# A change to a kernel

A Trainium2 kernel in raw Bass. Each change is traced through the code before it is run; then its result is given, and at the end why.

## The inputs

From the reference program:

~~~python
D_MODEL = 1024
BATCH = 1
SEQ = 512
DEPTH = 2
DEC_BATCH = 1
DEC_SEQ = 256
PAST_LEN = 128
GRID_W = 64
HEAD_DIM = 64
D_MIX = D_MODEL
A_HEADS = 4
A_DIM = A_HEADS * HEAD_DIM
A_LORA_W = 32
A_LORA_A = 32
A_LORA_G = 64
B_HEADS = 8
B_DIM = B_HEADS * HEAD_DIM
NA_KH_MAX = 8
NA_KW = 16
C_DIM = D_MIX - A_DIM - B_DIM
C_GROUPS = C_DIM // HEAD_DIM
HY_ORDER = 2
HY_BANDS = 16
HY_EMB = 1 + 2 * HY_BANDS
HY_FF = 64
HY_FAST_DECAY_PCT = 0.3
HY_SLOW_DECAY_PCT = 1.5
HY_TARGET = 1e-2
D_FF = 2816
NORM_EPS = 1e-5
GN_EPS = 64e-5
A_COLS = 3 * A_DIM + 2 * A_LORA_W + 2 * A_LORA_A + A_LORA_G
B_COLS = 3 * B_DIM
C_COLS = (HY_ORDER + 1) * C_DIM
N_PROJ = A_COLS + B_COLS + C_COLS
kernel_name = 'hybrid_bidir_rwkv7_natten2d_hyena_encoder'
~~~

The reference program's inputs, by name, type and shape:

~~~text
x_prompt: float32 [1, 512, 1024]
x_sample: float32 [1, 256, 1024]
norm_ffn1: float32 [2, 1024]
ffn1_w_in: float32 [2, 1024, 5632]
ffn1_w_out: float32 [2, 2816, 1024]
norm_mix: float32 [2, 1024]
w_in: float32 [2, 1024, 3264]
rwkv_mu: float32 [2, 960]
rwkv_w0: float32 [2, 2, 256]
rwkv_w_up: float32 [2, 2, 32, 256]
rwkv_a0: float32 [2, 2, 256]
rwkv_a_up: float32 [2, 2, 32, 256]
rwkv_g_up: float32 [2, 64, 256]
rwkv_k_k: float32 [2, 256]
rwkv_k_a: float32 [2, 256]
rwkv_r_k: float32 [2, 4, 64]
rwkv_ln_g: float32 [2, 256]
rwkv_ln_b: float32 [2, 256]
na_rpb: float32 [2, 8, 15, 31]
na_out_norm: float32 [2, 512]
hy_conv_w: float32 [2, 3, 768]
hy_conv_b: float32 [2, 768]
hy_ff_w1: float32 [2, 33, 64]
hy_ff_b1: float32 [2, 64]
hy_ff_w2: float32 [2, 64, 64]
hy_ff_b2: float32 [2, 64]
hy_ff_w3: float32 [2, 64, 1024]
hy_sin_freq: float32 [2, 64]
hy_bias: float32 [2, 2, 256]
hy_out_norm: float32 [2, 256]
w_out: float32 [2, 1024, 1024]
norm_ffn2: float32 [2, 1024]
ffn2_w_in: float32 [2, 1024, 5632]
ffn2_w_out: float32 [2, 2816, 1024]
final_norm: float32 [1024]
~~~

## The kernel

This version passes the check below. Parts that the changes do not touch are left out, as marked.

~~~python
from contextlib import ExitStack
import numpy as np
import concourse.bass as bass
from concourse import mybir
F32 = mybir.dt.float32
F32R = mybir.dt.float32r
BF16 = mybir.dt.bfloat16
ACT = mybir.ActivationFunctionType
ALU = mybir.AluOpType
AX = mybir.AxisListType
P = 128
LAYERS = 2
D = 1024
KT = D // P
SEQ, DEC = 512, 256
T = SEQ + DEC
# ... lines 17 to 20 left out
HD = 64
GRID = 64
A_DIM, B_DIM, C_DIM = 256, 512, 256
A_TILES, C_TILES, QK_TILES, V_TILES = 8, 6, 8, 4
PROJ_TILES = A_TILES + C_TILES + QK_TILES + V_TILES
OUT_TILES = D // P
FF_BLOCKS = [(0, 8), (8, 8), (16, 6)]
FF_USES = 2 * FT + len(FF_BLOCKS) * OUT_TILES
RAWS, SPLITS = 3, 4
USES = FF_USES + PROJ_TILES + OUT_TILES + FF_USES
CH = 64
CHUNKS = T // CH
HB = CHUNKS // 2
NORM_EPS, GN_EPS = 1e-5, 64e-5
DECAY_SCALE = -float(np.exp(-0.5))
TWO_PI_HI = 6.28125
TWO_PI_LO = float(2 * np.pi - 6.28125)
# ... lines 38 to 43 stand in the diff
         ("hy_ff_b1", 1), ("hy_ff_b2", 1), ("hy_sin_freq", 1), ("final_norm", 8)]
POFF = {}
NPAR = 0
# ... lines 47 to 60 stand in the diff
    COFF[_name] = NCONST
    NCONST += _n
LOW_D, LOW_O, UP_D, UP_O, LOW_S, UP_S, LOW_I, UP_I = range(8)
HCOLS = [("cos", 2048), ("sin", 2048), ("decay", 1536), ("z", 768), ("altrow", 512)]
HWCOLS = [("w1", 64), ("w2", 64), ("w3", 1024), ("skip", 512)]
HWOFF = {"w1": 0, "w2": 64, "w3": 128, "skip": 1152}
# ... lines 67 to 72 left out
class Events:
    def __init__(self, sem, keys):
        self.sem, self.count, self.sent = sem, {k: i + 1 for i, k in enumerate(keys)}, 0
        assert len(self.count) == len(keys)
    def at(self, *key):
        return self.sem, self.count[key]
    def inc(self, *key):
# ... lines 80 to 86 stand in the diff
        ctx.enter_context(nc.sbuf_tensor("fence", [P, 212000], mybir.dt.uint8))
        class Region:
            def __init__(self, at, end):
                self.at, self.end = (at + 31) // 32 * 32, end
# ... lines 91 to 95 left out
        LIMIT = 229368
        TILE = 4 * T
# ... lines 98 to 104 left out
        small = fix("small", [P, NSMALL])
        cst = fix("cst", [P, NCONST])
        Z = fix.at
        Z_SPLIT = Z + 2 * KT * TILE
        Z_MIXED = Z_SPLIT + 2 * SPLITS * 4 * KT * P
        Z_AFTER = Z_MIXED + OUT_TILES * TILE
# ... lines 111 to 117 left out
        top = Region(LIMIT - 2 * TILE - 64, LIMIT)
# ... lines 119 to 123 left out
        mixed = nc.alloc_sbuf_tensor_at("mixed", [P, OUT_TILES, T], F32, offset=Z_MIXED)
# ... lines 125 to 160 left out
        Mb, X = Mb_X[:, :, 0, :], Mb_X[:, :, 1, :]
        btok, Mrb = btok_Mrb[:, :, 0, :], btok_Mrb[:, :, 1, :]
        beta, kap = Nb, Na
        R = rb("R", [P, CHUNKS, 2, CH])
        Q = [rb("Q0", [P, HB, 2, CH]), Q1_]
        aft = Region(Z_AFTER, LIMIT)
        conv = aft("conv", [P, C_TILES, T])
# ... lines 168 to 184 stand in the diff
        ksin = hy("ksin", [P, 6, 512])
        kcos = hy("kcos", [P, 6, 512])
        altrow = hy("altrow", [1, 512])
        knyq = hy("knyq", [1, 2, 512])
# ... lines 189 to 203 left out
        LAG = 3
        ps = ctx.enter_context(nc.psum_tensor("ps", [P, 8, 512], F32))
        s_const, s_x, s_par = sem("const_loaded"), sem("x_loaded"), sem("par_loaded")
        s_hz, s_hy = sem("filter_inputs_loaded"), sem("hyena_tables_loaded")
        s_wa = [sem(f"w_tile_loaded{i}") for i in range(RAWS)]
        s_whi, s_w = sem("w_high_ready"), sem("w_split_ready")
        s_sq, s_acc, s_sum, s_root = sem("norm_squares"), sem("norm_squares_added"), sem("norm_sums"), sem("norm_root")
        s_ht, s_hhi, s_h = sem("h_tile_normed"), sem("h_high_ready"), sem("h_split_ready")
        s_gu, s_silu, s_mul, s_ahi, s_act = (sem(n) for n in (
            "gate_up_ready", "silu_done", "gated", "act_high_ready", "act_split_ready"))
        s_mhi, s_m, s_fin = sem("mixed_high_ready"), sem("mixed_split_ready"), sem("final_ready")
        s_fo, s_xup = sem("out_product_ready"), sem("x_updated")
# ... lines 216 to 224 stand in the diff
        L = range(LAYERS)
        DI = [(d, i) for d in range(2) for i in range(2)]
        BATCH = 11
        def layer_keys(fn):
            return [(l,) + k for l in L for k in fn()]
        def k_rp():
# ... lines 231 to 233 left out
            for d in range(2):
                out += [("sample", d, 0), ("lora", d, 0)]
# ... lines 236 to 244 left out
        def k_ra():
            out = [("kroot", i) for i in range(2)] + [("tanh",)]
            exps = lambda d, i: [(n, d, i) for n in ("expE", "expL", "expN")]
# ... lines 248 to 303 left out
        rp, ra_, rv = (Events(sem(n), layer_keys(k)) for n, k in
                       (("rwkv_products", k_rp), ("rwkv_activated", k_ra), ("rwkv_vector", k_rv)))
        hp, ha, hv = (Events(sem(n), layer_keys(k)) for n, k in
# ... lines 307 to 310 left out
        def cs(name, p0=0, p1=P):
            return cst[p0:p1, COFF[name]:COFF[name] + dict(CCOLS)[name]]
# ... lines 313 to 317 left out
        def bank(b, n=512):
            return ps[:, b, 0:n]
        def units(b):
            return ps[:, b, 0:HALF].rearrange("p (c t) -> p c t", t=CH)
        def wide_units(b):
            return ps[:, b:b + 2, 0:HALF].rearrange("p b (c a t) -> p b c a t", a=2, t=CH)
        def mask3(m):
            o = COFF["masks"] + CH * m
            return cst[:, o:o + CH].unsqueeze(1).unsqueeze(1).broadcast_to([P, 2, HB // 2, CH])
        def half_cols(t, i, f):
            return t[:, i, f * HB:(f + 1) * HB, :]
        BLOCKS = [(slice(0, CH), 0), (slice(CH, P), 1)]
        def table(tab, kt, ft):
# ... lines 331 to 336 stand in the diff
                out.append((8 + s if d == 0 else 11 - s, 1))
            return out
        def x_count(l, part):
            return 112 * l + {0: 0, 2: 48, 1: 64}[part]
        def use_base(l, part):
            return USES * l + [0, FF_USES, FF_USES + PROJ_TILES, FF_USES + PROJ_TILES + OUT_TILES][part]
        def ffn_tile(u):
            for b, (j0, nj) in enumerate(FF_BLOCKS):
# ... lines 345 to 376 left out
        def _(sp):
            sp.dma_start(x[:, :, :], xT).then_inc(s_x, 16)
            sp.dma_start(cst[:, :], const_d).then_inc(s_const, 16)
            def load_tile(n):
                if n >= RAWS:
                    sp.wait_ge(s_w, n - RAWS + 1)
                k = tile_k(n) * P
                sp.dma_start(wring[:, n % RAWS, :, :].rearrange("p k m -> p (k m)")[:, 0:k],
                             wa[n // USES, n % USES][:, 0:k]).then_inc(s_wa[n % RAWS], 16)
            for l in L:
                if l:
                    sp.wait_ge(s_h, 8 * 4 * l)
                sp.dma_start(par[:, :], par_d[l]).then_inc(s_par, 16)
                sp.dma_start(small[:, :], small_d[l]).then_inc(s_par, 16)
                for u in range(FF_USES + 3):
                    load_tile(USES * l + u)
                sp.wait_ge(s_xup, x_count(l, 0) + 48)
                sp.dma_start(outT, x[:, :, :]).then_inc(s_spill, 16)
                for u in range(FF_USES + 3, FF_USES + A_TILES + RAWS):
                    load_tile(USES * l + u)
                sp.wait_ge(s_spill, 16 * (l + 1))
                sp.wait_ge(*rv.at(l, "b", 1, 1, BATCH - 1, 1))
# ... lines 399 to 404 stand in the diff
                    flat = t[:, :, :].rearrange("p a b -> p (a b)") if len(t.shape) == 3 else t[:, :]
                    sp.dma_start(flat, hy_d[:, HOFF[n]:HOFF[n] + dict(HCOLS)[n]]).then_inc(loaded, 16)
                sp.dma_start(altrow[:, :], hy_d[0:1, HOFF["altrow"]:HOFF["altrow"] + 512]).then_inc(s_hy, 16)
                for u in range(FF_USES + PROJ_TILES + RAWS, USES):
                    load_tile(USES * l + u)
            sp.wait_ge(s_fin, 1)
            sp.dma_start(outT, hout[:, :, :]).then_inc(s_out, 16)
            sp.wait_ge(s_out, 16)
        @block.gpsimd
        def _(pool):
            for l in L:
# ... lines 416 to 421 left out
                pool.wait_ge(s_pj, 28 * l + 2 * A_TILES)
# ... lines 423 to 425 left out
        def _(pe):
            norms = [0]
            gns = [0]
            def mm(out, lhsT, rhs, start=True, stop=True):
                return pe.matmul(out, lhsT, rhs, start=start, stop=stop)
# ... lines 431 to 434 left out
            def norm():
                pe.wait_ge(s_acc, 7 * (norms[0] + 1))
                for f in range(2):
                    mm(bank(6 + f, HALF), cs("ones"), rstd[:, f * HALF:(f + 1) * HALF]).then_inc(s_sum, 1)
# ... lines 439 to 507 left out
            def batch(l, d, i, s, f):
                c0, o = f * HB, 4 * f
# ... lines 510 to 557 left out
            def lora(l, d, i):
                wr, arow = slice(32 * d, 32 * d + 32), slice(64 + 32 * d, 96 + 32 * d)
                lo = SOFF["lora"] + P * i
                mm(ps[:, 7, 0:DEC], small[wr, lo:lo + P], pa[wr, 6, SEQ:T]).then_inc(*rp.inc(l, "sample", d, i))
# ... lines 562 to 564 left out
                mm(ps[:, 7, DEC:2 * DEC], small[arow, lo:lo + P], pa[arow, 6, SEQ:T]).then_inc(*rp.inc(l, "lora", d, i))
            def rwkv(l):
                blk = cs("blk")
                for i in range(2):
# ... lines 569 to 572 left out
                    for f in range(2):
                        for c in range(HB):
                            for hd in range(2):
                                r = slice(64 * hd, 64 * hd + 64)
                                t0 = (f * HB + c) * CH
# ... lines 578 to 581 left out
                for d in range(2):
# ... lines 583 to 606 left out
                    for i in range(2):
                        for f in range(2):
                            c0 = f * HB
# ... lines 610 to 625 left out
                for i in range(2):
                    pe.wait_ge(*rv.at(l, "rk", i))
                    for s, (t0, tn) in enumerate(SEGS):
                        mm(bank(s, tn), blk, tmp[:, 0, t0:t0 + tn])
                        lo = SOFF["g_up"] + P * i
# ... lines 631 to 640 left out
            def filters(l):
# ... lines 642 to 644 left out
                mm(bank(2), cs("ones", 0, 1), hwt[0:1, HWOFF["skip"]:HWOFF["skip"] + 512]).then_inc(*hp.inc(l, "f1"))
# ... lines 646 to 648 left out
                m.then_inc(*hp.inc(l, "f2"))
                pe.wait_ge(*ha.at(l, "s2"))
                def taps(p):
                    if p > 1:
                        pe.wait_ge(*hv.at(l, "win", p - 2))
                    for dr in range(2):
                        lo = HWOFF["w3"] + 512 * dr
                        m = mm(bank(4 * (p % 2) + dr), h1[0:64, P * p:P * p + P], hwt[0:64, lo:lo + 512])
                    m.then_inc(*hp.inc(l, "f3", p))
                taps(0)
                for p in range(6):
# ... lines 660 to 664 left out
                    mm(bank(6 + s), cs("ones"), ab[:, :], False, k == (3 if s == 0 else 1)).then_inc(*hp.inc(l, "fabs", p))
                pe.wait_ge(*hv.at(l, "eo", 5))
                pe.wait_ge(s_hy, 48 * (l + 1))
                for ft in range(6):
# ... lines 669 to 679 left out
                    m.then_inc(*hp.inc(l, "kern", ft))
            def hyena(l):
                for g in range(6):
# ... lines 683 to 686 left out
                    m.then_inc(*hp.inc(l, "tr", g))
                for o in range(2):
                    if o == 0:
                        pe.wait_ge(*hv.at(l, "tr", 5))
                    src = vt if o == 0 else zt
                    for ft in range(6):
# ... lines 693 to 702 left out
                        m.then_inc(*hp.inc(l, "dft", o, ft))
                    pe.wait_ge(*hv.at(l, "dft", o, 5))
                    if o == 0:
                        for tt in range(6):
                            if tt >= 2:
                                pe.wait_ge(*hv.at(l, "inv", 0, tt - 2))
# ... lines 709 to 713 left out
                            mm(out, altrow[0:1, 0:P], xnyq[0:1, s, :], False, True).then_inc(*hp.inc(l, "inv", 0, tt))
                        pe.wait_ge(*hv.at(l, "inv", 0, 5))
                    else:
                        for i in range(2):
                            if i:
                                pe.wait_ge(*hv.at(l, "inv", 1, 0))
                            for s, (t0, tn) in enumerate(SEGS):
                                kts = 4 if s == 0 else 2
                                out = bank(4 + s, tn)
                                for kt in range(kts):
                                    for tab, y in ((hcos, yc), (hsin, ys)):
                                        rhs = tab[:, kt, :] if s == 0 else tab[:, kt, 0:512:2]
                                        mm(out, y[:, 4 * s + kt, P * i:P * i + P], rhs, kt == 0 and tab is hcos, False)
                                m = mm(out, xnyq[0:1, s, P * i:P * i + P], altrow[0:1, 0:tn], False, True)
                            m.then_inc(*hp.inc(l, "inv", 1, i))
# ... lines 729 to 779 stand in the diff
                for i in range(QK_TILES):
                    w = tile_in(use_base(l, 1) + A_TILES + C_TILES + i)
                    if i >= 2:
                        pe.wait_ge(s_qkc, 14 * l + i - 1)
                    for s, (t0, tn) in enumerate(SEGS):
                        for c in range(KT):
                            m = mm3(bank(2 * (i % 2) + s, tn), w_k(w, c), h_k(c, slice(t0, t0 + tn)), c == 0, c == KT - 1)
                    m.then_inc(s_qk, 1)
                pe.wait_ge(s_qkc, 14 * l + 8)
                assert SPLITS == V_TILES
                for i in range(V_TILES):
                    tile_in(use_base(l, 1) + A_TILES + C_TILES + QK_TILES + i)
                for tt in range(6):
                    if tt >= 2:
                        pe.wait_ge(s_qkc, 14 * l + 8 + tt - 1)
# ... lines 795 to 798 left out
                pe.wait_ge(s_qkc, 14 * (l + 1))
# ... lines 800 to 834 left out
        def _(sa):
            A = sa.activation
# ... lines 837 to 851 left out
            def split_to(n):
                while split[0] <= min(n, LAYERS * USES - 1):
                    t = split[0]
                    sa.wait_ge(s_wa[t % RAWS], 16 * (t // RAWS + 1))
                    if t >= SPLITS:
                        sa.wait_ge(*tile_used(t - SPLITS))
                    k = tile_k(t)
                    sa.copy(wh[:, t % SPLITS, 0:k, :], wring[:, t % RAWS, 0:k, :]).then_inc(s_whi, 1)
                    split[0] += 1
            def square(m, ready):
# ... lines 862 to 865 left out
                A(sqb[:, m % 2, :], x[:, m, :], ACT.Square).then_inc(s_sq, 1)
            hmade = [0]
            def high_h():
                for c in range(KT):
                    n = KT * hmade[0] + c
                    sa.wait_ge(s_ht, n + 1)
                    sa.copy(hh[:, c, :], sqb[:, c % 2, :]).then_inc(s_hhi, 1)
# ... lines 873 to 878 left out
            def ffn(l, f, cap):
                n = use_base(l, 3 if f else 0)
                for b, (j0, nj) in enumerate(FF_BLOCKS):
                    for j in range(j0, j0 + nj):
                        split_to(min(n + 3, cap))
                        n += 2
                        for hf_ in range(2):
# ... lines 886 to 889 left out
                            A(silu[:, u % 2, :], bank(2 * (u % 2), HALF), ACT.Silu).then_inc(s_silu, 1)
# ... lines 891 to 893 left out
                            sa.copy(ah[:, j - j0, hf_ * HALF:(hf_ + 1) * HALF], gated[:, u % 2, :]).then_inc(s_ahi, 1)
# ... lines 895 to 900 left out
            def copy_raw(l, i, bufs, cap):
                pi = 14 * l + i
                split_to(min(use_base(l, 1) + i + 2, cap))
                for s, (t0, tn) in enumerate(SEGS):
# ... lines 905 to 907 left out
                    sa.copy(bufs[pi % 2][:, 1 + t0 + s:1 + t0 + s + tn], bank(2 * (pi % 2) + s, tn)).then_inc(s_raw, 1)
            def sigmoids(l, d, i):
                sa.wait_ge(*rp.at(l, "lora", d, i))
# ... lines 911 to 916 left out
                A(tmp[:, 1, SEQ:T], ps[:, 7, DEC:2 * DEC], ACT.Sigmoid, bias=a0).then_inc(*ra_.inc(l, "sig", d, i))
            def exps(l, d, i):
                use_log_exp()
                sa.wait_ge(*rv.at(l, "cum", d, i))
                A(tmp[:, 0, :], tmp[:, 0, :], ACT.Exp).then_inc(*ra_.inc(l, "expE", d, i))
                A(tmp[:, 3, :], tmp[:, 2, :], ACT.Exp).then_inc(*ra_.inc(l, "expL", d, i))
                A(tmp[:, 2, :], tmp[:, 2, :], ACT.Exp, scale=-1.0).then_inc(*ra_.inc(l, "expN", d, i))
            def batch(l, d, i, s, f):
# ... lines 925 to 954 left out
                elif s == 5:
                    sa.wait_ge(*rv.at(l, "first", d, i, 5, f))
# ... lines 957 to 964 left out
                elif s == 9:
                    sa.wait_ge(*rv.at(l, "first", d, i, 9, f))
# ... lines 967 to 970 left out
            def rwkv(l):
# ... lines 972 to 977 left out
                A(pa[0:64, 6, :], pa[0:64, 6, :], ACT.Tanh).then_inc(*ra_.inc(l, "tanh"))
# ... lines 979 to 1010 left out
            def gn(tile):
# ... lines 1012 to 1014 left out
                A(sqb[:, n % 2, :], mixed[:, tile, :], ACT.Square).then_inc(s_g1, 1)
# ... lines 1016 to 1019 left out
            def filters(l):
                sa.wait_ge(*hp.at(l, "f1"))
                sa.copy(skipb[:, :], bank(2)).then_inc(*ha.inc(l, "skip"))
                for n in (1, 2):
                    sa.wait_ge(*hv.at(l, f"a{n}"))
                    A(h1[0:64, :], arg[0:64, :], ACT.Sin).then_inc(*ha.inc(l, f"s{n}"))
                for p in range(6):
                    sa.wait_ge(*hv.at(l, "win", p))
                    if p:
                        sa.wait_ge(*hp.at(l, "fabs", p - 1))
                    A(af[:, :], hf[:, :], ACT.Abs)
                    A(ab[:, :], hb[:, :], ACT.Abs).then_inc(*ha.inc(l, "abs", p))
            def qkv(l, cap):
                for i in range(QK_TILES):
# ... lines 1034 to 1075 stand in the diff
            def mix_out(l):
                sa.wait_ge(s_g4, 6 * (l + 1))
                last = use_base(l, 2)
                for k in range(OUT_TILES):
# ... lines 1080 to 1091 left out
            for l in L:
# ... lines 1093 to 1102 left out
                for i in range(A_TILES):
                    copy_raw(l, i, raw, cap_a)
                sa.wait_ge(s_mixd, 14 * l + A_TILES)
                rwkv(l)
                sa.wait_ge(*rv.at(l, "done", 1))
                split_to(use_base(l, 1) + A_TILES)
                high_h()
                sa.wait_ge(s_zero, 2 * l + 2)
                for i in range(A_TILES, A_TILES + C_TILES):
                    copy_raw(l, i, hraw, cap_b)
                sa.wait_ge(s_mixd, 14 * (l + 1))
# ... lines 1114 to 1120 stand in the diff
                        gn_root(6 * l + i - 1)
                gn_root(6 * l + 3)
                sa.wait_ge(s_g4, 6 * l + 4)
                filters(l)
# ... lines 1125 to 1135 left out
        def _(ve):
# ... lines 1137 to 1139 left out
            TT, TS, STT = ve.tensor_tensor, ve.tensor_scalar, ve.scalar_tensor_tensor
            M, AD, SU = ALU.mult, ALU.add, ALU.subtract
            def step(ins):
                steps[0] += 1
                ins.then_inc(s_vstep, 1)
                ve.wait_ge(s_vstep, steps[0])
# ... lines 1146 to 1154 left out
            def add_squares(m):
# ... lines 1156 to 1158 left out
                if m:
                    TT(rstd[:, :], sqb[:, 0, :] if m == 1 else rstd[:, :], sqb[:, m % 2, :], AD).then_inc(s_acc, 1)
            hmade = [0]
            def split_h(gain):
                base = KT * hmade[0]
                for c in range(KT + 1):
                    if c < KT:
                        if c >= 2:
                            ve.wait_ge(s_h, base + c - 1)
                        STT(sqb[:, c % 2, :], x[:, c, :], prm(gain, c), rstd[:, :], M, M).then_inc(s_ht, 1)
# ... lines 1169 to 1183 left out
            def add_out(l, part, v, factor, banks):
# ... lines 1185 to 1189 left out
                STT(xs, bank(banks + v % 4, HALF), factor, xs, M, AD).then_inc(s_xup, 1)
# ... lines 1191 to 1245 left out
            def batch(l, d, i, s, f):
                k, o = (l, "b", d, i), 4 * f
                masks = ((LOW_D, LOW_O, LOW_S, LOW_I), (UP_D, UP_O, UP_S, UP_I))
# ... lines 1249 to 1251 left out
                half = lambda t: t[:, h, :].rearrange("p (b c) t -> p b c t", b=2)
# ... lines 1253 to 1267 left out
                elif s == 1:
                    w3 = wide_units(o)
                    for r, a in BLOCKS:
                        dst = Lak_bd[r, h, a, :].rearrange("p (b c) t -> p b c t", b=2)
# ... lines 1272 to 1284 left out
                elif s == 5:
                    TT(X[:, h, :], X[:, h, :], units(o), AD).then_inc(*rv.inc(l, "first", d, i, s, f))
                    ve.wait_ge(*rv.at(l, "first", d, i, s, f))
# ... lines 1288 to 1297 left out
                elif s == 9:
                    w = wide_units(o + 2)
                    TT(q3(1), r3(1), w[:, :, :, 1, :], AD).then_inc(*rv.inc(l, "first", d, i, s, f))
                    for r, a in BLOCKS:
                        dst = Q0_bd[r, h, a, :].rearrange("p (b c) t -> p b c t", b=2)
                        m = TT(dst, r3(0)[r], w[r, :, :, 0, :], AD)
                else:
                    w = wide_units(o)
                    eye = cs("eye").unsqueeze(1).unsqueeze(1).broadcast_to([P, 2, HB // 2, CH])
# ... lines 1307 to 1345 left out
            def rwkv(l):
# ... lines 1347 to 1362 left out
                for d in range(2):
# ... lines 1364 to 1378 left out
                    for s in range(1, 8):
# ... lines 1380 to 1385 left out
                        for c, col in chain(d, s):
# ... lines 1387 to 1389 left out
                            else:
                                got = ps[:, 0, 0:256].rearrange("p (i q t) -> p i q t", i=2, q=2)[:, :, col, :]
# ... lines 1392 to 1428 left out
            def gn(tile, gain, c):
                ve.wait_ge(s_g3, gns[0] + 1)
                STT(mixed[:, tile, :], mixed[:, tile, :], prm(gain, c), sqb[:, gns[0] % 2, :], M, M).then_inc(s_g4, 1)
                gns[0] += 1
            def reduce_arg(l, n, column):
                ve.wait_ge(*hp.at(l, f"f{n}"))
# ... lines 1435 to 1442 left out
                TS(a, a, PI, -PI, ALU.min, ALU.max).then_inc(*hv.inc(l, f"a{n}"))
            def filters(l):
                reduce_arg(l, 1, 18)
                reduce_arg(l, 2, 19)
                for p in range(6):
                    ve.wait_ge(*hp.at(l, "f3", p))
# ... lines 1449 to 1463 left out
                ve.wait_ge(*hp.at(l, "fabs", 5))
# ... lines 1465 to 1469 left out
                for ft in range(6):
                    s = 0 if ft < 4 else 1
                    wf = cst[:, COFF["wf"] + ft:COFF["wf"] + ft + 1]
                    ve.wait_ge(*hp.at(l, "kern", ft))
# ... lines 1474 to 1487 left out
            def hyena(l):
                for g in range(6):
                    ve.wait_ge(*hp.at(l, "tr", g))
                    ve.tensor_copy(vt[:, g, :], ps[:, 4 + g % 2, 0:256])
                    ve.tensor_copy(x1t[:, g, :], ps[:, 4 + g % 2, 256:512]).then_inc(*hv.inc(l, "tr", g))
                for o in range(2):
                    kcol = slice(256 * o, 256 * o + 256)
                    for ft in range(6):
                        ve.wait_ge(*hp.at(l, "dft", o, ft))
# ... lines 1497 to 1508 left out
                        TT(ys[:, ft, :], prod[:, 2, :], prod[:, 3, :], AD).then_inc(*hv.inc(l, "dft", o, ft))
                    if o == 0:
                        for tt in range(6):
                            ve.wait_ge(*hp.at(l, "inv", 0, tt))
                            TT(zt[:, tt, :], x1t[:, tt, :], ps[:, 4 + tt % 2, 0:256], M).then_inc(*hv.inc(l, "inv", 0, tt))
                    else:
                        for i in range(2):
                            ve.wait_ge(*hp.at(l, "inv", 1, i))
                            for s, (t0, tn) in enumerate(SEGS):
                                m = TT(mixed[:, 6 + i, t0:t0 + tn], conv[:, 4 + i, t0:t0 + tn], bank(4 + s, tn), M)
                            m.then_inc(*hv.inc(l, "inv", 1, i))
# ... lines 1520 to 1558 stand in the diff
                for k in range(OUT_TILES):
                    if k == 1:
                        split_to(use_base(l, 2))
                    ve.wait_ge(s_mhi, 8 * l + k + 1)
                    TT(ml[:, k, :], mixed[:, k, :], mh[:, k, :].bitcast(F32), SU).then_inc(s_m, 1)
                for m in range(OUT_TILES):
                    split_to(use_base(l, 2) + m + 2)
# ... lines 1566 to 1577 left out
            for l in L:
# ... lines 1579 to 1601 left out
                ve.wait_ge(s_qkc, 14 * (l + 1))
# ... lines 1603 to 1614 left out
def constants():
    c = np.zeros((P, NCONST), np.float32)
    p = np.arange(P)
    row, col = (p % CH)[:, None], np.arange(CH)[None, :]
    def put(name, v):
        c[0:v.shape[0], COFF[name]:COFF[name] + v.shape[1]] = v
    put("ident", np.eye(P))
    put("ones", np.ones((P, P)))
    put("blk", (p[:, None] // HD == p[None, :] // HD) / float(HD))
    low, up, same = col < row, col > row, col // 16 == row // 16
    put("masks", np.concatenate([-1.0 * (low & same), -1.0 * (low & ~same), -1.0 * (up & same), -1.0 * (up & ~same),
                                 1.0 * low, 1.0 * up, 1.0 * (col <= row), 1.0 * (col >= row)], 1))
    put("eye", 1.0 * (col == row))
    put("alt", (1.0 - 2.0 * (p % 2))[:, None])
    wf = np.zeros((P, 6))
    for ft in range(6):
        n = SEQ if ft < 4 else DEC
# ... lines 1632 to 1642 stand in the diff
    n = np.arange(512)
    ang = 2 * np.pi * ((n[:, None] * n[None, :]) % 1024) / 1024.0
    rows = lambda a: a.reshape(4, P, 512).transpose(1, 0, 2).reshape(P, 2048)
    c[:, HOFF["cos"]:HOFF["cos"] + 2048] = rows(np.cos(ang))
    c[:, HOFF["sin"]:HOFF["sin"] + 2048] = rows(np.sin(ang))
    deltas = np.abs(np.linspace(np.log(1e-2) / 1.5, np.log(1e-2) / 0.3, C_DIM))
    for s, (t0, tn) in enumerate(SEGS):
        t = np.linspace(0.0, 1.0, tn)
        dec = np.exp(-t[:, None] * deltas[None, :]).reshape(tn // P, P, C_DIM).transpose(1, 0, 2)
        o = HOFF["decay"] + 256 * (t0 // P)
        c[:, o:o + 256 * (tn // P)] = dec.reshape(P, -1)
        w = 2 * np.pi * np.arange(tn) / tn
        f = np.linspace(1e-4, 15, 16)
        fw = f[:, None] * w[None, :]
        z = np.concatenate([t[None, :], np.cos(fw), -np.sin(fw)], 0)
# ... lines 1658 to 1663 stand in the diff
    out = {"xT": np.ascontiguousarray(x.T.reshape(KT, P, T).transpose(1, 0, 2))}
    def tiles(w):
        k, n = w.shape
        return w.reshape(k // P, P, n // P, P).transpose(2, 1, 0, 3).reshape(n // P, P, -1)
    wa, par, small, hw = [], [], [], []
    for l in range(LAYERS):
        def ffn(w_in, w_out):
            t, parts = tiles(w_in), []
            for j0, nj in FF_BLOCKS:
                parts.append(np.stack([t[j0:j0 + nj], t[FT + j0:FT + j0 + nj]], 1).reshape(2 * nj, P, -1))
# ... lines 1674 to 1679 left out
        wa.append(np.concatenate([ffn(a["ffn1_w_in"][l], a["ffn1_w_out"][l]), tiles(wp), tiles(a["w_out"][l]),
                                  ffn(a["ffn2_w_in"][l], a["ffn2_w_out"][l])], 0))
        pr = np.zeros((P, NPAR), np.float32)
        for name, n in PCOLS:
            v = (a[name] if name == "final_norm" else a[name][l]).reshape(-1)
            if v.size < n * P:
                v = np.concatenate([v, np.zeros(n * P - v.size, np.float32)])
            pr[:, POFF[name]:POFF[name] + n] = v.reshape(n, P).T
        par.append(pr)
        sm = np.zeros((P, NSMALL), np.float32)
# ... lines 1690 to 1696 stand in the diff
        hh[0:64, 64:128] = a["hy_ff_w2"][l]
        hh[0:64, 128:1152] = a["hy_ff_w3"][l]
# ... lines 1699 to 1705 stand in the diff
    from concourse.bass_utils import run_bass_kernel_spmd as _run
    arrays = pack(inputs)
    nc = _bacc.Bacc("TRN2", target_bir_lowering=False, num_devices=1)
    args = [nc.dram_tensor(n, v.shape, mybir.dt.from_np(v.dtype), kind="ExternalInput").ap() for n, v in arrays.items()]
    args.append(nc.dram_tensor("outT", (P, KT, T), F32, kind="ExternalOutput").ap())
    build(nc, *args)
    r = _run(nc, [arrays], core_ids=[0])
    y = r.results[0]["outT"].transpose(2, 1, 0).reshape(T, D)
    return np.ascontiguousarray(y[:SEQ][None]), np.ascontiguousarray(y[SEQ:][None])
~~~

## The check

Each version is built for the chip and then run in the instruction-level simulator with its race detector on. The run must end, and the outputs must be finite and agree with the reference within bounds. A version can fail by a data race, a semaphore race, a deadlock, NaN or inf, wrong values, a read of memory that it has not written, or a refusal by the build. The simulator fills memory that was never written with NaN and refuses most reads of bytes that still belong to an earlier tile. The race detector takes semaphore waits and drains, with what follows from them, as order. Queue order serves between TensorE's matmuls and transposes, except in the row-tile case below; on another engine it does not order a compute instruction's write after an earlier compute instruction's read, whatever the distance. It also counts as data races, when nothing orders them, two engines on one PSUM bank and 32-partition quadrant, reads included; two matmuls from different row tiles of one tiling mode into one bank and quadrant; and two Pool instructions in which different Q7 cores both read or both write the same 16 partitions, the cores being counted from each operand's start partition. A wait on an engine's compute instruction covers its earlier compute instructions. Most reads of SBUF or PSUM bytes last written under another tensor's name are refused, padding included.

## Change 1, to the kernel above

~~~diff
--- before.py
+++ after.py
@@ -38,6 +38,12 @@
 MAGIC = float(1.5 * 2 ** 23)
 PI = 3.1415925
 NEG = -1e30
+PAIRS, QUADS = 4, 12
+KEYS = 256
+KEY_BASE = [0, 64, 192, 256, 512, 512]
+V_OF = [(0, 1), (4, 5), (5, 6), (2, 3)]
+V_COLUMN = [0, 16, 32, 48, 8, 24, 40]
+QUAD_OF = [(hp, 4) for hp in range(PAIRS)] + [(hp, g) for hp in range(PAIRS) for g in (0, 2)]
 PCOLS = [("norm_ffn1", 8), ("norm_mix", 8), ("norm_ffn2", 8), ("rwkv_mu", 8), ("rwkv_w0", 4), ("rwkv_a0", 4),
          ("rwkv_k_k", 2), ("rwkv_k_a", 2), ("rwkv_r_k", 2), ("rwkv_ln_g", 2), ("rwkv_ln_b", 2),
          ("na_out_norm", 4), ("hy_conv_w", 18), ("hy_conv_b", 6), ("hy_out_norm", 2),
@@ -47,14 +53,13 @@
 for _name, _n in PCOLS:
     POFF[_name] = NPAR
     NPAR += _n
-SCOLS = [("lora", 256), ("g_up", 256), ("rpb", 120)]
+SCOLS = [("lora", 256), ("g_up", 256)]
 SOFF = {}
 NSMALL = 0
 for _name, _n in SCOLS:
     SOFF[_name] = NSMALL
     NSMALL += _n
-CCOLS = [("ident", 128), ("ones", 128), ("blk", 128), ("masks", 512), ("eye", 64), ("alt", 1), ("wf", 6),
-         ("shift", 128), ("colmask", 64)]
+CCOLS = [("ident", 128), ("ones", 128), ("blk", 128), ("masks", 512), ("eye", 64), ("alt", 1), ("wf", 6)]
 COFF = {}
 NCONST = 0
 for _name, _n in CCOLS:
@@ -80,7 +85,8 @@
         self.sent += 1
         assert self.count[key] == self.sent, (key, self.count[key], self.sent)
         return self.sem, 1
-def build(nc, xT, wa, par_d, small_d, const_d, hy_d, hw_d, outT):
+def build(nc, xT, wa, par_d, small_d, const_d, hy_d, hw_d, bias_d, outT):
+    v_rows = nc.dram_tensor("v_rows", (LAYERS, SEQ, B_DIM), F32).ap()
     with ExitStack() as ctx:
         def sem(name):
             return ctx.enter_context(nc.semaphore(name))
@@ -168,17 +174,17 @@
         q_at = aft.at
         qT = aft("qT", [P, 4, T])
         kT = aft("kT", [P, 4, T])
-        vta = aft("vta", [P, 6, 512])
+        vnat = aft("vnat", [P, 6, 512])
         hw = Region(q_at, LIMIT)
         hraw = [hw(f"hraw{i}", [P, T + 3]) for i in range(2)]
         hnb = hw("hnb", [P, T + 1])
         na = Region(Z, Z_MIXED)
-        bias = na("bias", [P, 8, 16, 64])
-        SCB = 4
-        sc = na("sc", [P, SCB, 512])
-        nmax, ssum, rsum = [na(n, [P, SCB]) for n in ["nmax", "ssum", "rsum"]]
-        pTp = [na(f"pTp{i}", [P, 4, 512]) for i in range(2)]
-        pTs = [na(f"pTs{i}", [P, 2, 256]) for i in range(2)]
+        SCB, BIASES = 3, 4
+        bias = na("bias", [P, BIASES, 4, KEYS])
+        vwin = na("vwin", [P, 7, 512])
+        sc = na("sc", [P, SCB, 4, KEYS])
+        pT = na("pT", [P, 2, 2, 512])
+        rmax, nmax, ssum, rsum = [na(n, [P, SCB, 4]) for n in ["rmax", "nmax", "ssum", "rsum"]]
         hy = Region(Z, Z_MIXED)
         hcos = hy("hcos", [P, 4, 512])
         hsin = hy("hsin", [P, 4, 512])
@@ -216,9 +222,10 @@
         s_pj, s_raw, s_mixd = sem("proj_ready"), sem("raw_copied"), sem("raw_mixed")
         s_qk, s_qkc = sem("qkv_ready"), sem("qkv_copied")
         s_vstep, s_astep = sem("vector_step"), sem("scalar_step")
-        s_bp, s_bv = sem("bias_products"), sem("bias_placed")
+        s_bias = [sem(f"bias_loaded{i}") for i in range(BIASES)]
+        s_vout, s_vw = sem("v_rows_stored"), sem("v_windows_loaded")
         s_sc, s_sm, s_pr, s_pn = sem("scores_ready"), sem("scores_biased"), sem("exp_done"), sem("probs_normed")
-        s_tr, s_tc, s_pv, s_pvc = sem("probs_turned"), sem("turned_copied"), sem("attn_out"), sem("attn_out_copied")
+        s_tr, s_tc, s_pv, s_pvc = sem("probs_turned"), [sem(f"turned_copied{a}") for a in range(2)], sem("attn_out"), sem("attn_out_copied")
         s_g1, s_g2, s_g3, s_g4 = sem("gnorm_squares"), sem("gnorm_sums"), sem("gnorm_root"), sem("gnorm_done")
         s_zero, s_eps, s_out = sem("pads_zeroed"), sem("eps_set"), sem("stored")
         s_spill, s_back, s_clear = sem("x_spilled"), sem("x_back"), sem("block_diagonals_cleared")
@@ -331,6 +338,18 @@
             if ft < 4:
                 return tab[:, kt, P * ft:P * ft + P]
             return tab[:, kt, 256 * (ft - 4):256 * (ft - 4) + 256:2]
+        def grid(ap, rows):
+            return ap.rearrange("p (r c) -> p c r", r=rows)
+        def columns(ap, rows):
+            return ap.rearrange("p (c r) -> p c r", r=rows)
+        def quad_columns(ap, g):
+            if g < 4:
+                return grid(ap[:, 0:SEQ], 8)[:, 16 * g:16 * g + 32, :]
+            return grid(ap[:, SEQ:T], 4)
+        def v_of(l, hd, g, kt):
+            slot = (use_base(l, 1) + A_TILES + C_TILES + QK_TILES + hd // 2) % SPLITS
+            v0 = P * slot + HD * (hd % 2)
+            return vwin[:, V_OF[g][kt], v0:v0 + HD] if g < 4 else vnat[:, 4 + kt, v0:v0 + HD]
         def chain(d, s):
             out = [(s if d == 0 else 7 - s, 0)]
             if s < 4:
@@ -399,6 +418,25 @@
                 sp.dma_start(x[:, :, :], outT).then_inc(s_back, 16)
                 for u in range(FF_USES + A_TILES + RAWS, FF_USES + PROJ_TILES + RAWS):
                     load_tile(USES * l + u)
+                for tt in range(4):
+                    sp.wait_ge(s_qkc, 14 * l + 8 + tt + 1)
+                    sp.dma_start(v_rows[l, P * tt:P * tt + P, :], vnat[:, tt, :]).then_inc(s_vout, 16)
+                def load_bias(k):
+                    n = QUADS * l + k
+                    if k >= BIASES:
+                        sp.wait_ge(s_sm, n - BIASES + 1)
+                    sp.dma_start(bias[:, n % BIASES, :, :].rearrange("p u k -> p (u k)"), bias_d[l, k])\
+                        .then_inc(s_bias[n % BIASES], 16)
+                sp.wait_ge(s_qkc, 14 * (l + 1))
+                for k in range(BIASES):
+                    load_bias(k)
+                sp.wait_ge(s_vout, 64 * (l + 1))
+                for t in (0, 1, 2, 3, 4, 5, 6):
+                    c0 = V_COLUMN[t]
+                    sp.dma_start(vwin[:, t, :], v_rows[l].rearrange("(r c) e -> c r e", c=GRID)[c0:c0 + 16, :, :])\
+                        .then_inc(s_vw, 16)
+                for k in range(BIASES, QUADS):
+                    load_bias(k)
                 sp.wait_ge(s_g4, 6 * l + 4)
                 sp.dma_start(hwt[:, :], hw_d[l]).then_inc(s_hz, 16)
                 for t, n, loaded in ((hz, "z", s_hz), (hdecay, "decay", s_hz), (hcos, "cos", s_hy), (hsin, "sin", s_hy)):
@@ -729,51 +767,50 @@
                 for i in range(2):
                     gnorm()
             def attention(l):
-                for g in range(16):
-                    if 16 * l + g >= 2:
-                        pe.wait_ge(s_bv, 16 * l + g - 1)
-                    for k in range(4):
-                        lo = COFF["shift"] + 63 - (4 * g + k)
-                        for half in range(2):
-                            m = mm(ps[64 * half:64 * half + 64, 4 + g % 2, 120 * k:120 * k + 120], cst[0:31, lo:lo + 64],
-                                   small[0:31, SOFF["rpb"]:SOFF["rpb"] + 120])
-                    m.then_inc(s_bp, 1)
-                pe.wait_ge(s_bv, 16 * (l + 1))
-                def scores(u):
-                    hd, i = u // 6, u % 6
-                    r = slice(64 * (hd % 2), 64 * (hd % 2) + 64)
-                    k0, kn = (0, 512) if i < 4 else (512, 256)
-                    n = 48 * l + u
+                def scores(k):
+                    hp_, g0 = QUAD_OF[k]
+                    n = QUADS * l + k
                     if n >= 2:
                         pe.wait_ge(s_sm, n - 1)
-                    mm(bank(u % 2, kn), qT[r, hd // 2, P * i:P * i + P], kT[r, hd // 2, k0:k0 + kn]).then_inc(s_sc, 1)
-                def turn(u):
-                    n = 48 * l + u
+                    for g in (g0, g0 + 1):
+                        for a in range(2):
+                            r = slice(64 * a, 64 * a + 64)
+                            m = mm(ps[:, 2 * (n % 2) + a, KEYS * (g - g0):KEYS * (g - g0) + KEYS],
+                                   qT[r, hp_, P * g:P * g + P], kT[r, hp_, KEY_BASE[g]:KEY_BASE[g] + KEYS])
+                    m.then_inc(s_sc, 1)
+                def turn(k):
+                    n = QUADS * l + k
                     pe.wait_ge(s_pn, n + 1)
+                    for a in range(2):
+                        if n:
+                            pe.wait_ge(s_tc[a], n)
+                        for j in range(4):
+                            m = pe.transpose(ps[:, 4 + a, P * j:P * j + P],
+                                             sc[:, n % SCB, 2 * a + j // 2, P * (j % 2):P * (j % 2) + P], cs("ident"))
+                        m.then_inc(s_tr, 1)
+                def weigh(k):
+                    hp_, g0 = QUAD_OF[k]
+                    n = QUADS * l + k
+                    for a in range(2):
+                        pe.wait_ge(s_tc[a], n + 1)
                     if n >= 2:
-                        pe.wait_ge(s_tc, n - 1)
-                    for k in range(4 if u % 6 < 4 else 2):
-                        m = pe.transpose(ps[:, 2 + u % 2, P * k:P * k + P], sc[:, u % SCB, P * k:P * k + P], cs("ident"))
-                    m.then_inc(s_tr, 1)
-                def weigh(hd):
-                    r = slice(64 * (hd % 2), 64 * (hd % 2) + 64)
-                    pe.wait_ge(s_tc, 48 * l + 6 * hd + 6)
-                    if hd >= 1:
-                        pe.wait_ge(s_pvc, 8 * l + hd)
-                    slot = (use_base(l, 1) + A_TILES + C_TILES + QK_TILES + hd // 2) % SPLITS
-                    v0 = P * slot + HD * (hd % 2)
-                    for k in range(4):
-                        mm(ps[r, 4, :], vta[:, k, v0:v0 + HD], pTp[hd % 2][:, k, :], k == 0, k == 3)
-                    for k in range(2):
-                        m = mm(ps[r, 5, 0:256], vta[:, 4 + k, v0:v0 + HD], pTs[hd % 2][:, k, :], k == 0, k == 1)
+                        pe.wait_ge(s_pvc, n - 1)
+                    if g0 < 4:
+                        pe.wait_ge(s_vw, 112 * (l + 1))
+                    for e in range(2):
+                        for kt in range(2):
+                            j = 2 * e + kt
+                            for a in range(2):
+                                m = mm(ps[64 * a:64 * a + 64, 6 + n % 2, P * e:P * e + P], v_of(l, 2 * hp_ + a, g0 + e, kt),
+                                       pT[:, n % 2, a, P * j:P * j + P], kt == 0, kt == 1)
                     m.then_inc(s_pv, 1)
-                for u in range(48 + LAG + 1):
-                    if u < 48:
-                        scores(u)
-                    if LAG <= u < 48 + LAG:
-                        turn(u - LAG)
-                    if u > LAG and (u - LAG) % 6 == 0:
-                        weigh((u - LAG) // 6 - 1)
+                for k in range(QUADS + 3):
+                    if k < QUADS:
+                        scores(k)
+                    if 2 <= k < QUADS + 2:
+                        turn(k - 2)
+                    if k >= 3:
+                        weigh(k - 3)
                 for i in range(4):
                     gnorm()
             def qkv(l):
@@ -1034,42 +1071,43 @@
                     split_to(min(use_base(l, 1) + A_TILES + C_TILES + i + 2, cap))
                     sa.wait_ge(s_qk, 14 * l + i + 1)
                     dst = qT if i < 4 else kT
+                    scale = HD ** -0.5 if i < 4 else 1.0
                     for s, (t0, tn) in enumerate(SEGS):
-                        m = sa.copy(dst[:, i % 4, t0:t0 + tn], bank(2 * (i % 2) + s, tn))
+                        src, to = bank(2 * (i % 2) + s, tn), dst[:, i % 4, t0:t0 + tn]
+                        if i < 4 or s == 0:
+                            m = A(columns(to, tn // GRID), grid(src, tn // GRID), ACT.Copy, scale=scale)
+                        else:
+                            m = sa.copy(to, src)
                     m.then_inc(s_qkc, 1)
                 split_to(cap)
                 for tt in range(6):
                     sa.wait_ge(s_qk, 14 * l + 8 + tt + 1)
-                    sa.copy(vta[:, tt, :], bank(tt % 2)).then_inc(s_qkc, 1)
+                    sa.copy(vnat[:, tt, :], bank(tt % 2)).then_inc(s_qkc, 1)
             def attention(l):
-                def exps(u):
-                    kn = 512 if u % 6 < 4 else 256
-                    sa.wait_ge(s_sm, 48 * l + u + 1)
-                    b = u % SCB
-                    A(sc[:, b, 0:kn], sc[:, b, 0:kn], ACT.Exp, bias=nmax[:, b:b + 1],
-                      accum_out=ssum[:, b:b + 1]).then_inc(s_pr, 1)
-                def turned(u):
-                    hd, i = u // 6, u % 6
-                    sa.wait_ge(s_tr, 48 * l + u + 1)
-                    if i == 0 and 8 * l + hd >= 2:
-                        sa.wait_ge(s_pv, 8 * l + hd - 1)
-                    if i < 4:
-                        dst, kn = pTp[hd % 2][:, :, P * i:P * i + P], 4
-                    else:
-                        dst, kn = pTs[hd % 2][:, :, P * (i - 4):P * (i - 3)], 2
-                    sa.copy(dst, ps[:, 2 + u % 2, 0:P * kn].rearrange("p (k q) -> p k q", q=P)).then_inc(s_tc, 1)
-                def weighed(hd):
-                    r = slice(64 * (hd % 2), 64 * (hd % 2) + 64)
-                    sa.wait_ge(s_pv, 8 * l + hd + 1)
-                    sa.copy(mixed[r, 2 + hd // 2, 0:512], ps[r, 4, :])
-                    sa.copy(mixed[r, 2 + hd // 2, 512:768], ps[r, 5, 0:256]).then_inc(s_pvc, 1)
-                for u in range(48 + LAG + 2):
-                    if u < 48:
-                        exps(u)
-                    if LAG <= u < 48 + LAG:
-                        turned(u - LAG)
-                    if u > LAG + 1 and (u - LAG - 1) % 6 == 0:
-                        weighed((u - LAG - 1) // 6 - 1)
+                def exps(k):
+                    n = QUADS * l + k
+                    b = n % SCB
+                    sa.wait_ge(s_sm, n + 1)
+                    for u in range(4):
+                        m = A(sc[:, b, u, :], sc[:, b, u, :], ACT.Exp, bias=nmax[:, b, u:u + 1], accum_out=ssum[:, b, u:u + 1])
+                    m.then_inc(s_pr, 1)
+                def turned(k):
+                    n = QUADS * l + k
+                    sa.wait_ge(s_tr, 2 * n + 2)
+                    sa.copy(pT[:, n % 2, 1, :], bank(5)).then_inc(s_tc[1], 1)
+                def weighed(k):
+                    hp_, g0 = QUAD_OF[k]
+                    n = QUADS * l + k
+                    rows = 8 if g0 < 4 else 4
+                    sa.wait_ge(s_pv, n + 1)
+                    sa.copy(quad_columns(mixed[:, 2 + hp_, :], g0), columns(ps[:, 6 + n % 2, 0:256], rows)).then_inc(s_pvc, 1)
+                for k in range(QUADS + 3):
+                    if k < QUADS:
+                        exps(k)
+                    if 2 <= k < QUADS + 2:
+                        turned(k - 2)
+                    if k >= 3:
+                        weighed(k - 3)
             def high_mixed(l, tiles):
                 for k in tiles:
                     sa.copy(mh[:, k, :], mixed[:, k, :]).then_inc(s_mhi, 1)
@@ -1114,7 +1152,7 @@
                 qkv(l, cap_b)
                 use_log_exp()
                 attention(l)
-                sa.wait_ge(s_pvc, 8 * (l + 1))
+                sa.wait_ge(s_pvc, QUADS * (l + 1))
                 for i in range(4):
                     gn(2 + i)
                     if i:
@@ -1520,39 +1558,41 @@
                 for i in range(2):
                     gn(6 + i, "hy_out_norm", i)
             def attention(l):
-                for g in range(16):
-                    ve.wait_ge(s_bp, 16 * l + g + 1)
-                    src = ps[:, 4 + g % 2, 0:480].rearrange("p (k h d) -> p h d k", k=4, h=8)
-                    cm = COFF["colmask"] + 4 * g
-                    for half in range(2):
-                        r = slice(64 * half, 64 * half + 64)
-                        for hd in range(8):
-                            m = TT(bias[r, hd, half:half + 15, 4 * g:4 * g + 4], src[r, hd, :, :],
-                                   cst[r, cm:cm + 4].unsqueeze(1).broadcast_to([64, 15, 4]), AD)
-                    m.then_inc(s_bv, 1)
-                def smooth(u):
-                    hd, i = u // 6, u % 6
-                    kn, rows, top = (512, 8, 7 - 2 * i) if i < 4 else (256, 4, 7 - 2 * (i - 4))
-                    n = 48 * l + u
+                def smooth(k):
+                    hp_, g0 = QUAD_OF[k]
+                    n = QUADS * l + k
+                    b = n % SCB
+                    ve.wait_ge(s_bias[n % BIASES], 16 * (n // BIASES + 1))
                     ve.wait_ge(s_sc, n + 1)
                     if n >= SCB:
-                        ve.wait_ge(s_tr, n - SCB + 1)
-                    g = sc[:, u % SCB, 0:kn]
-                    step(STT(g.rearrange("p (r c) -> p r c", c=64), bank(u % 2, kn).rearrange("p (r c) -> p r c", c=64),
-                             HD ** -0.5, bias[:, hd, top:top + rows, :], M, AD))
-                    ve.tensor_reduce(nmax[:, u % SCB:u % SCB + 1], g, AX.X, ALU.max, negate=True).then_inc(s_sm, 1)
-                def normed(u):
-                    kn = 512 if u % 6 < 4 else 256
-                    ve.wait_ge(s_pr, 48 * l + u + 1)
-                    b = u % SCB
-                    step(ve.reciprocal(rsum[:, b:b + 1], ssum[:, b:b + 1]))
-                    TS(sc[:, b, 0:kn], sc[:, b, 0:kn], rsum[:, b:b + 1], None, M).then_inc(s_pn, 1)
-                ve.wait_ge(s_bv, 16 * (l + 1))
-                for u in range(48 + LAG - 1):
-                    if u < 48:
-                        smooth(u)
-                    if u >= LAG - 1:
-                        normed(u - LAG + 1)
+                        ve.wait_ge(s_tr, 2 * (n - SCB + 1))
+                    for u in range(4):
+                        a, e = u // 2, u % 2
+                        m = ve.tensor_tensor_reduce(sc[:, b, u, :], ps[:, 2 * (n % 2) + a, KEYS * e:KEYS * e + KEYS],
+                                                    bias[:, n % BIASES, u, :], 1.0, -3e38, AD, ALU.max, rmax[:, b, u:u + 1])
+                    step(m)
+                    TS(nmax[:, b, :], rmax[:, b, :], -1.0, None, M).then_inc(s_sm, 1)
+                def normed(k):
+                    n = QUADS * l + k
+                    b = n % SCB
+                    ve.wait_ge(s_pr, n + 1)
+                    step(ve.reciprocal(rsum[:, b, :], ssum[:, b, :]))
+                    for u in range(4):
+                        m = TS(sc[:, b, u, :], sc[:, b, u, :], rsum[:, b, u:u + 1], None, M)
+                    m.then_inc(s_pn, 1)
+                def turned(k):
+                    n = QUADS * l + k
+                    ve.wait_ge(s_tr, 2 * n + 1)
+                    if n >= 2:
+                        ve.wait_ge(s_pv, n - 1)
+                    ve.tensor_copy(pT[:, n % 2, 0, :], bank(4)).then_inc(s_tc[0], 1)
+                for k in range(QUADS + 2):
+                    if k < QUADS:
+                        smooth(k)
+                    if 1 <= k <= QUADS:
+                        normed(k - 1)
+                    if k >= 2:
+                        turned(k - 2)
                 for i in range(4):
                     gn(2 + i, "na_out_norm", i)
             def mix_out(l):
@@ -1632,11 +1672,6 @@
         wf[:, ft] = 1.0 / n
     wf[0, 0], wf[0, 4] = 0.5 / SEQ, 0.5 / DEC
     put("wf", wf)
-    m = np.arange(P)
-    put("shift", 1.0 * (np.arange(31)[:, None] == 78 - m[None, :]))
-    qc, kc = (p % GRID)[:, None], np.arange(GRID)[None, :]
-    start = np.clip(qc - 8, 0, GRID - 16)
-    put("colmask", np.where((kc >= start) & (kc < start + 16), 0.0, NEG))
     return c
 def hyena_constants():
     c = np.zeros((P, NHY), np.float32)
@@ -1658,6 +1693,23 @@
         c[0:33, HOFF["z"] + t0:HOFF["z"] + t0 + tn] = z
     c[:, HOFF["altrow"]:HOFF["altrow"] + 512] = 1.0 - 2.0 * (n % 2)
     return c
+def bias_layout(rpb):
+    out = np.full((LAYERS, QUADS, P, 2, 2, KEYS), NEG, np.float32)
+    for n, (pair, g0) in enumerate(QUAD_OF):
+        for e in range(2):
+            rows = 8 if g0 < 4 else 4
+            q = P * (g0 + e) - (0 if g0 < 4 else SEQ) + np.arange(P)[:, None]
+            qc, qr = q // rows, q % rows
+            k = np.arange(KEYS)[None, :]
+            if g0 < 4:
+                kc, kr = (KEY_BASE[g0 + e] + k) // rows, (KEY_BASE[g0 + e] + k) % rows
+            else:
+                kc, kr = k % GRID, k // GRID
+            first = np.clip(qc - 8, 0, GRID - 16)
+            inside = (kc >= first) & (kc < first + 16)
+            got = rpb[:, 2 * pair:2 * pair + 2, kr - qr + 7, np.clip(kc - qc + 15, 0, 30)]
+            out[:, n, :, :, e, :] = np.where(inside, got, np.float32(NEG)).transpose(0, 2, 1, 3)
+    return out.reshape(LAYERS, QUADS, P, 4 * KEYS)
 def pack(inputs):
     a = {k: np.ascontiguousarray(v) for k, v in inputs.items()}
     x = np.concatenate([a["x_prompt"][0], a["x_sample"][0]], 0)
@@ -1690,7 +1742,6 @@
         sm[:, SOFF["lora"]:SOFF["lora"] + 256] = np.concatenate(
             [a["rwkv_w_up"][l].reshape(64, 256), a["rwkv_a_up"][l].reshape(64, 256)], 0)
         sm[0:64, SOFF["g_up"]:SOFF["g_up"] + 256] = a["rwkv_g_up"][l]
-        sm[0:31, SOFF["rpb"]:SOFF["rpb"] + 120] = a["na_rpb"][l].transpose(2, 0, 1).reshape(31, 120)
         small.append(sm)
         hh = np.zeros((P, NHW), np.float32)
         hh[0:33, 0:64] = a["hy_ff_w1"][l]
@@ -1699,7 +1750,7 @@
         hh[0:1, 1152:1664] = a["hy_bias"][l].reshape(1, 512)
         hw.append(hh)
     out.update(wa=np.stack(wa), par=np.stack(par), small=np.stack(small),
-               const=constants(), hyc=hyena_constants(), hyw=np.stack(hw))
+               const=constants(), hyc=hyena_constants(), hyw=np.stack(hw), bias=bias_layout(a["na_rpb"]))
     return out
 def kernel(**inputs):
     import concourse.bacc as _bacc
~~~

### Trace

1. The diff in order.
- Constants: `PAIRS`, `QUADS = 12`, `KEYS = 256`, `KEY_BASE`, `V_OF`, `V_COLUMN`, `QUAD_OF`; `rpb`, `shift` and `colmask` leave the packed tables.
- `build` gains `bias_d` and a DRAM tensor `v_rows`; `vta` becomes `vnat`.
- Region `na`: `bias` 4 slots, `vwin`, `sc` 3 slots, `pT`, four statistics.
- Semaphores: `s_bias[4]`, `s_vout`, `s_vw`, `s_tc[2]` arrive; `s_bp`, `s_bv` leave.
- Helpers `grid`, `columns`, `quad_columns`, `v_of`.
- SP: stores V rows, loads bias and V windows.
- PE: `scores` (banks 0-3), `turn` (4, 5), `weigh` (6, 7).
- ACT: permuted q/k copies, `exps`, `turned` (bank 5), `weighed`. DVE: `smooth`, `normed`, `turned` (bank 4).
- Host: `bias_layout`, `pack`.

2. Space and offsets. `small` loses 120 floats and `cst` 192, so `Z` falls by 1248 bytes, which is 39*32, and alignment modulo 32 is unchanged. New `na`: 16384 + 14336 + 12288 + 8192 + 4*64 = 51456 bytes; the old one was above 61440. Room is no issue. The part past 49152 lies on the first split slot; the old `pTp` covered those bytes too, after the V matmuls. The new writes there, `pT[:,1,1,:]` and the statistics, follow `s_tr` or `s_sc`, hence PE's `pe.wait_ge(s_qkc, 14 * (l + 1))`.

3. Geometry. Prompt q and k are stored column-major, index 8c+r. Tile g holds columns 16g..16g+15. Windows run from clip(qc-8,0,48) for 16 columns: g=0 needs 0..22, base 0 gives 0..31; g=1 needs 8..38, base 64/8 = 8 gives 8..39; g=2 needs 24..54, base 24 gives 24..55; g=3 needs 40..63, base 32 gives 32..63. All are covered. V tiles: g=1 uses windows 4, 5 at columns 8 and 24; g=2 uses 24 and 40; g=3 uses 32 and 48. They match the bases.

4. Do sample keys agree? q is permuted with 4 rows (`i < 4`), but k with `s == 1` is a plain copy. `bias_layout` uses `k % GRID, k // GRID` for g>=4 and `q // rows` for queries; `v_of` takes natural `vnat[:, 4 + kt]`. The three agree. Output `columns(ps, 4)` is 64x4 into `grid(..., 4)`; prompt is 32x8 starting at column 16*g0. Both shapes match. The scale 1/8 moves into the q copy, and the old STT scale is gone, so it is applied once.

5. Host bias. `got` has shape (L, 2, 128, 256), transposed to (L, 128, 2, 256), matching `out[:, n, :, :, e, :]`; the flat order is u = 2a+e. `smooth` uses a=u//2, e=u%2, and `turn` uses u=2a+j//2. Argument order in `pack` puts `bias` last, before `outT`. It fits the signature.

6. V round trip. `sp.wait_ge(s_qkc, 14 * l + 8 + tt + 1)` covers the ACT write of `vnat[:, tt]`. Four stores give 64, and `sp.wait_ge(s_vout, 64 * (l + 1))` is the full total before any read of `v_rows`; the Trainium skill's DMA page says only the full increment shows that data landed. Seven window loads give 112; PE waits `112 * (l + 1)`. Each source is 16x8x512 for a destination of 128x512: equal element counts, partition 8c+r, every element written once. The printed lines show no shape test that would refuse it.

7. Bias slots. The first four loads wait for `s_qkc` 14(l+1): the h operands they overwrite have been read. Load 4 waits `s_sm >= 1`, load 11 `s_sm >= 8`. `smooth(n)` waits 16*(n//4+1) on the slot's own semaphore. Only one load per slot is outstanding, so no partial counts mix. In layer 1, n=12 goes to slot 0 with wait 64, the fourth load.

8. PE scores. Row tiles a=0 and a=1 go to banks 2(n%2) and 2(n%2)+1. Do two row tiles share a bank? For g0 and g0+1 the bank depends on a only, so never. Reuse waits `s_sm >= n-1`, raised after `step(m)`, so DVE has read both banks of quad n-2. The two start flags per bank serve disjoint columns, each a single matmul.

9. Turns. Bank 4+a at n waits `s_tc[a] >= n`, the copy of n-1. DVE reads bank 4 after 2n+1, ACT bank 5 after 2n+2; PE may then be on the other bank only. `sc` is reused by `smooth(n)` after `s_tr >= 2(n-2)`, meaning turn(n-3) complete; through `s_pn` and `s_pr` this also orders `rmax`, `nmax`, `ssum`, `rsum`.

10. ACT `turned` writes `pT[:, n % 2, 1, :]` with only `sa.wait_ge(s_tr, 2 * n + 2)`, while DVE also waits `s_pv`. Can weigh(n-2) still read it? For n=2, k=4: iteration 3 already ran `weighed(0)` with `s_pv >= 1`. For n=7, k=9: iteration 8 ran `weighed(5)`, `s_pv >= 6` = n-1. At n=12 all of layer 0 was waited for. The earlier wait in ACT's stream closes it.

11. Weigh. Bank 6+n%2 waits `s_pvc >= n-1`. K is 128, and a chooses partitions 0-63 or 64-127, separate column tiles. Per e, both halves start at kt=0 and add at kt=1; e=1 starts after e=0 ended, so by the skill's PSUM page the cleared bits harm no open sum. Later `gnorm` follows ACT squares, which follow `s_pvc` 12(l+1).

12. Deadlock? Iteration 3: DVE `smooth(3)` needs turn(0); PE turn(0) sits in iteration 2 and needs `normed(0)`, DVE iteration 1. PE turn(1) needs both copies of quad 0, made in iteration 2. Iteration 4: DVE `turned(2)` needs `s_pv >= 1`, PE iteration 3. PE `weigh(1)` needs `s_tc >= 2`: DVE and ACT iteration 3, which need turn(1), before it. Last: turn(11) at k=13, weigh(11) and weighed(11) at k=14. Bias 4 follows the V windows, which need only V copies. No cycle.

13. Operands. `tensor_tensor_reduce` takes one PSUM and one SBUF input, fp32, with a [P,1] accumulator; `step(m)` stands before `TS` reads `rmax`. Its exact signature is not visible. Copy with a float scale and strided free dims keeps dim 0 on partitions. Masked scores near -1e30 exponentiate to 0; each row has valid keys, so sums are positive.

14. Forecast: nothing found fails. The riskiest new access is ACT's write of `pT` half 1, closed by `weighed(k - 3)` one iteration earlier. The remaining doubt is builder acceptance of the reshaping window load and the fused reduce.

Verdict before the run: it passes the check (chance of passing: 81 in 100).

### Result

The version passed the check. It also gave the right result on a Trainium2 chip.

## Why change 1 passed

A near version failed with a semaphore race:

~~~text
SemaphoreRace: PE (I-7317) waits for semaphore $145 turned_copied >= 1, which can be met by DVE (I-27808) (incremented it to 1) and also by Activation (I-23690) (incremented it to 2): on hardware the wait may pass after either.
~~~

From that version to this one:

~~~diff
--- before.py
+++ after.py
@@ -226,5 +226,5 @@
         s_vout, s_vw = sem("v_rows_stored"), sem("v_windows_loaded")
         s_sc, s_sm, s_pr, s_pn = sem("scores_ready"), sem("scores_biased"), sem("exp_done"), sem("probs_normed")
-        s_tr, s_tc, s_pv, s_pvc = sem("probs_turned"), sem("turned_copied"), sem("attn_out"), sem("attn_out_copied")
+        s_tr, s_tc, s_pv, s_pvc = sem("probs_turned"), [sem(f"turned_copied{a}") for a in range(2)], sem("attn_out"), sem("attn_out_copied")
         s_g1, s_g2, s_g3, s_g4 = sem("gnorm_squares"), sem("gnorm_sums"), sem("gnorm_root"), sem("gnorm_done")
         s_zero, s_eps, s_out = sem("pads_zeroed"), sem("eps_set"), sem("stored")
@@ -784,5 +784,5 @@
                     for a in range(2):
                         if n:
-                            pe.wait_ge(s_tc, 2 * (n - 1) + a + 1)
+                            pe.wait_ge(s_tc[a], n)
                         for j in range(4):
                             m = pe.transpose(ps[:, 4 + a, P * j:P * j + P],
@@ -792,5 +792,6 @@
                     hp_, g0 = QUAD_OF[k]
                     n = QUADS * l + k
-                    pe.wait_ge(s_tc, 2 * n + 2)
+                    for a in range(2):
+                        pe.wait_ge(s_tc[a], n + 1)
                     if n >= 2:
                         pe.wait_ge(s_pvc, n - 1)
@@ -1094,5 +1095,5 @@
                     n = QUADS * l + k
                     sa.wait_ge(s_tr, 2 * n + 2)
-                    sa.copy(pT[:, n % 2, 1, :], bank(5)).then_inc(s_tc, 1)
+                    sa.copy(pT[:, n % 2, 1, :], bank(5)).then_inc(s_tc[1], 1)
                 def weighed(k):
                     hp_, g0 = QUAD_OF[k]
@@ -1585,5 +1586,5 @@
                     if n >= 2:
                         ve.wait_ge(s_pv, n - 1)
-                    ve.tensor_copy(pT[:, n % 2, 0, :], bank(4)).then_inc(s_tc, 1)
+                    ve.tensor_copy(pT[:, n % 2, 0, :], bank(4)).then_inc(s_tc[0], 1)
                 for k in range(QUADS + 2):
                     if k < QUADS:
~~~

The easiest place to break was the hand-back of the turned probabilities, because two engines now empty the transpose banks: DVE copies `bank(4)` and ACT copies `bank(5)`. In the near version both copies incremented one `s_tc`, and PE waited for `2 * (n - 1) + a + 1`. For n=1, a=0 that is 1, a count that either copy of quad 0 can supply. The message says this: `turned_copied >= 1` can be met by DVE or by Activation. ACT waits for `s_tr` 2n+2 and DVE for 2n+1, but nothing orders the two copies against each other. Had ACT come first, PE could have transposed into bank 4 while DVE still read it; that outcome is not run.

Here `s_tc` is a list, `.then_inc(s_tc[0], 1)` belongs to DVE alone and `.then_inc(s_tc[1], 1)` to ACT alone. `pe.wait_ge(s_tc[a], n)` then names the one engine that reads bank 4+a, and `weigh` waits on both for n+1. The deciding rule, that a wait must not be satisfiable by different unordered increments, comes from the message and the check. The Trainium skill's PSUM page supports the need: one bank and quadrant must not be accessed by two engines at once.

The trace in hindsight. The forecast was right. Step 9 decided it: it ties bank 4+a to `s_tc[a] >= n`, the copy of n-1, though it never says why each semaphore has one incrementing engine. Step 10 correctly closes ACT's missing `s_pv` wait through `weighed(k - 3)`.

One false phrase, in step 9: "PE may then be on the other bank only". For a=0 PE waits on `s_tc[0]` alone, so while ACT copies bank 5 of quad n-1, PE may be on bank 4 of quad n; but while either copy of a quad still runs, PE may also be in `weigh` of the quad before or in later `scores`, on banks 6, 7 or 0-3. The bank separation still holds.

Step 13's doubt about the fused reduce and step 14's about the window load are settled by the accepted build and the chip run.

To carry over. When a change splits one copy stage between two engines, check that a counted PE wait cannot be met by either engine's increment; one semaphore per incrementing engine made it hold here.
